# Hybrid transformer block: sparse, convolutional and memory branches, Strassen feed-forward

A Trainium2 kernel in Tile, and a series of changes to it. Each change is traced through the code, then its result is given.

The kernel runs one block over 1024 tokens in eight row tiles: a projected compressed, selected and windowed attention branch with a gated convolution, a memory attention stage, and a feed-forward with matrix blocks multiplied by a Strassen scheme. Most fp32 operands are split into two F32R parts and multiplied by two or three matmuls in PSUM; ScalarE and VectorE empty the banks, and with GpSimd they normalise and apply the softmax. Intermediate results pass through DRAM tiles such as x1_d, x2_d and hid_d. Pools with a fixed number of slots per tag hold the SBUF and PSUM tiles; a tile takes its slot at its first write and gives it back after its last reader. Semaphores generated from the recorded reads and writes order the engines, so slot counts decide how far one stage may run ahead of another.

## The inputs

The reference program's inputs, by name, type and shape:

~~~text
x: float32 [1, 1024, 1024]
mem: float32 [1, 256, 1024]
rel_bias: float32 [8, 32]
norms: float32 [1, 6, 1024]
mem_norm: float32 [1, 1024]
gn_nsa: float32 [1, 512]
gn_conv: float32 [1, 512]
w_in: float32 [1, 1024, 2840]
w_out: float32 [1, 1024, 1024]
cmp_pe: float32 [1, 32, 64]
cmp_k_w1: float32 [1, 2048, 128]
cmp_k_w2: float32 [1, 128, 64]
cmp_v_w1: float32 [1, 2048, 128]
cmp_v_w2: float32 [1, 128, 64]
conv_w: float32 [1, 3, 512]
mem_wq: float32 [1, 1024, 256]
mem_wkv: float32 [1, 1024, 512]
mem_wo: float32 [1, 256, 1024]
ffn_wg: float32 [1, 1024, 2816]
ffn_wu: float32 [1, 1024, 2816]
ffn_wd: float32 [1, 2816, 1024]
~~~

## The kernel

This version passes the check below. Parts that the changes do not touch are left out, as marked.

~~~python
from contextlib import ExitStack
import numpy as np
import concourse.bass as bass
import concourse.tile as tile
from concourse import mybir
from concourse._compat import with_exitstack
F32 = mybir.dt.float32
F32R = mybir.dt.float32r
AF = mybir.ActivationFunctionType
OP = mybir.AluOpType
AX = mybir.AxisListType
PSUM = bass.MemoryType.PSUM
DRAM = bass.MemoryType.DRAM
P = 128
D = 1024
S = 1024
NT = S // P
KT = D // P
H = 8
G = 2
DH = 64
NBLK = 16
NEG = -1e30
EPS = 1e-6
FH = 2816
FT = FH // P
MEMN = 256
MH = 4
BUCKET_START = [0, 1, 2, 3, 4, 5, 6, 7, 8, 9, 10, 11, 12, 13, 14, 15, 16, 19, 21, 24, 27, 31,
                35, 40, 46, 52, 59, 67, 77, 87, 99, 113]
C_Q, C_KC, C_VC, C_KS, C_VS, C_KW, C_VW, C_GL, C_CB, C_CC, C_CX = (
    0, 512, 640, 768, 896, 1024, 1152, 1280, 1304, 1816, 2328)
def _bucket(d):
    return int(np.searchsorted(np.asarray(BUCKET_START), d, side="right")) - 1
# ... lines 35 to 56 left out
def hymba_kernel(ctx: ExitStack, tc: tile.TileContext, a, out: bass.AP):
    nc = tc.nc
    V, A, Gp, T, Y = nc.vector, nc.scalar, nc.gpsimd, nc.tensor, nc.sync
    def pool(st, name, bufs=1, side="left", space=None):
        kw = {"space": space} if space is not None else {"side": side}
        if space is not DRAM:
            kw["reuse_waits"] = "tile"
        return st.enter_context(tc.tile_pool(name=name, bufs=bufs, **kw))
    def f(t):
        return t.bitcast(F32)
    def dram(name, shape, dt=F32):
        return dpool.tile(shape, dt, name=name)
    def bcast_rows(ap, n):
        return bass.AP(tensor=ap.tensor, offset=ap.offset, ap=[[0, P], [1, n]])
# ... lines 71 to 74 left out
    ident = const.tile([P, P], F32, name="ident")
    Y.dma_start(ident, a["ident"])
    cols = const.tile([P, 44], F32, name="cols")
    ones = const.tile([P, P], F32, name="ones")
    Gp.memset(ones, 1.0)
    def gain(pl, ap, name):
        t = pl.tile([P, D], F32, name=name, bufs=1)
        Y.dma_start(t, bcast_rows(ap, D))
        return t
    def rsqrt(pl, ssq, n, w, name):
        v = pl.tile([P, w], F32, name=name + "v")
        V.tensor_scalar(v, ssq, -0.5 / n, -0.5 * EPS, op0=OP.mult, op1=OP.add)
        y = pl.tile([P, w], F32, name=name + "y")
        A.activation(y, v, AF.Ln, scale=-2.0)
        A.activation(y, y, AF.Exp, scale=-0.5)
        if w == 1:
            V.scalar_tensor_tensor(v, y, v, y, op0=OP.mult, op1=OP.mult)
        else:
            V.tensor_tensor(v, v, y, OP.mult)
            V.tensor_tensor(v, v, y, OP.mult)
        V.scalar_tensor_tensor(y, v, 1.5, y, op0=OP.add, op1=OP.mult)
        return y
    def split(hi, lo, src, lo_eng=None):
        A.activation(hi, src, AF.Copy)
        (lo_eng or V).tensor_tensor(lo, src, f(hi), OP.subtract)
    def mm3(ps, lh, ll, rh, rl, start, stop):
        T.matmul(ps, lh, rh, start=start, stop=False)
        T.matmul(ps, lh, rl, start=False, stop=False)
        T.matmul(ps, ll, rh, start=False, stop=stop)
    def pre_norm(pl, x_t, g_t, n=D):
        junk = pl.tile([P, n], F32, name="h")
        ssq = small.tile([P, 1], F32, name="ssq")
        A.activation(junk, x_t, AF.Square, accum_out=ssq)
        r = rsqrt(small, ssq, n, 1, "pre")
        V.scalar_tensor_tensor(junk, x_t, r, g_t, op0=OP.mult, op1=OP.mult)
        return junk
    def transpose_split(psp, h, hi, lo, tok):
        for c in range(2):
            ps = psp.tile([P, 4, P], F32, name="tr") if psp is not None else bank("t", (P, 4, P))
            for k in range(4):
                T.transpose(ps[:, k, :], h[:, (4 * c + k) * P:(4 * c + k + 1) * P], ident)
            split(hi[:, 4 * c:4 * c + 4, tok], lo[:, 4 * c:4 * c + 4, tok], ps)
    def transpose_copy(psp, h, dst, tok):
        for c in range(2):
            ps = psp.tile([P, 4, P], F32, name="tr") if psp is not None else bank("t", (P, 4, P))
            for k in range(4):
                T.transpose(ps[:, k, :], h[:, (4 * c + k) * P:(4 * c + k + 1) * P], ident)
            A.activation(dst[:, 4 * c:4 * c + 4, tok], ps, AF.Copy)
    def post_norm(pl, ps, x_t, g_t):
        junk = pl.tile([P, D], F32, name="h")
        ssq = small.tile([P, 1], F32, name="ssq")
        A.activation(junk, ps, AF.Square, accum_out=ssq)
        r = rsqrt(small, ssq, D, 1, "post")
        V.scalar_tensor_tensor(junk, ps, r, g_t, op0=OP.mult, op1=OP.mult)
        V.tensor_tensor(x_t, x_t, junk, OP.add)
    def load_w(pl, src, n=P, name="w", kt=KT, lo_eng=None, bufs=None):
        raw = pl.tile([P, kt, n], F32, name=name + "r", bufs=bufs)
        Y.dma_start(raw, src.rearrange("(k p) c -> p k c", p=P))
        hi = pl.tile([P, kt, n], F32R, name=name + "h", bufs=bufs)
        lo = pl.tile([P, kt, n], F32R, name=name + "l", bufs=bufs)
        split(hi, lo, raw, lo_eng or Gp)
        return hi, lo
    w_in, norms = a["w_in"], a["norms"]
    ORD = list(range(NT))
# ... lines 139 to 147 left out
    vst = at.tile([P, NT, 2, G, P], F32R, name="vst")
    gates = at.tile([P, NT, H, 3], F32, name="gates")
    kcst = at.tile([P, G, DH], F32R, name="kcst")
    vcs = at.tile([DH, G, DH], F32, name="vcs")
    ct = at.tile([P, H, 120], F32, name="ct")
    rc = at.tile([P, NT], F32, name="rc")
    addc = at.tile([P, 4, NBLK], F32, name="addc")
# ... lines 155 to 157 left out
    with ExitStack() as st:
        hp = pool(st, "hT", side="right")
        hh = hp.tile([P, KT, S], F32R, name="hh")
        hl = hp.tile([P, KT, S], F32R, name="hl")
        pmm = pool(st, "pmm", bufs=4, space=PSUM)
        ptr = pool(st, "ptr", bufs=2, space=PSUM)
        with ExitStack() as s2:
# ... lines 165 to 167 left out
            wvr = wvp.tile([P, KT, vg], F32, name="wvr")
            g0 = gain(wvp, norms[0, 0], "g0")
            xs = []
            for i in range(NT):
                x_t = xp.tile([P, D], F32, name="x")
# ... lines 173 to 180 left out
                if i == 1:
                    wvh = wvp.tile([P, KT, vg], F32R, name="wvh")
                    wvl = wvp.tile([P, KT, vg], F32R, name="wvl")
                    split(wvh, wvl, wvr, Gp)
            cin = wvp.tile([44, P], F32, name="cin")
# ... lines 186 to 190 left out
            ps = ptr.tile([P, 44], F32, name="tr")
            T.transpose(ps, cin, ident[:44, :44])
            V.tensor_copy(cols, ps)
            for i in range(NT):
                tok = slice(i * P, (i + 1) * P)
                ps = pmm.tile([P, vg], F32, name="mm")
# ... lines 197 to 214 left out
        def prep_step():
            if prep_done:
                Gp.dma_start(*prep_done.pop())
            if prep_live:
                raw, sc, dst = prep_live.pop()
                hl_ = prp.tile([P, 2, D], F32R, name="phl", bufs=2)
# ... lines 221 to 230 left out
            if prep_q:
                src, sc, dst = prep_q.pop(0)
                raw = prp.tile([P, D], F32, name="praw")
                Y.dma_start(raw.rearrange("p (k c) -> p k c", k=KT) if len(src.shape) == 3 else raw, src)
                prep_live.append((raw, sc, dst))
        def proj_t(c0, post):
            wh, wl = load_w(wst, w_in[0, :, c0:c0 + P])
            prep_n[0] += 1
            if prep_n[0] % 2 == 0:
                prep_step()
            pss = [pmm.tile([P, 512], F32, name="mm") for _ in range(2)]
            for k in range(KT):
                for n in range(2):
                    tok = slice(n * 512, (n + 1) * 512)
                    mm3(pss[n], wh[:, k, :], wl[:, k, :], hh[:, k, tok], hl[:, k, tok], k == 0, k == KT - 1)
            for n in range(2):
                post(n, pss[n], slice(n * 512, (n + 1) * 512))
        with ExitStack() as s2:
            cp = pool(s2, "conv", side="right")
            for c in range(4):
                cct = cp.tile([P, S], F32, name="cct")
                u = cp.tile([P, S + 2], F32, name="u")
                y = cp.tile([P, S], F32, name="y")
                oc = cp.tile([P, S], F32, name="oc")
                V.memset(u[:, 0:2], 0.0)
                def post_cc(n, ps, tok):
                    A.activation(cct[:, tok], ps, AF.Copy)
                def post_cx(n, ps, tok):
                    V.tensor_tensor(u[:, n * 512 + 2:n * 512 + 514], ps, cct[:, tok], OP.mult)
                def post_cb(n, ps, tok):
                    V.tensor_tensor(oc[:, tok], ps, y[:, tok], OP.mult)
# ... lines 262 to 268 left out
                ocs = cp.tile([P, 2, S], F32R, name="ocs", bufs=2)
# ... lines 270 to 273 left out
                if c == 0:
                    sqc = prp.tile([P, S], F32, name="sqc")
# ... lines 276 to 279 left out
        def conv_stat():
            ps = ptr.tile([P, NT], F32, name="tr")
            for i in range(NT):
                T.matmul(ps[:, i:i + 1], sqc[:, i * P:(i + 1) * P], ones[:, 0:1], start=True, stop=True)
            V.tensor_copy(rc, rsqrt(prp, ps, 512, NT, "gc"))
        with ExitStack() as s2:
            cp = pool(s2, "cmp", side="right")
            peT = cols[:, 28:44]
            w2k = cp.tile([P, 2, DH], F32, name="w2k")
            w2v = cp.tile([P, DH], F32, name="w2v")
# ... lines 290 to 293 left out
            def cmp_proj(kind, c0, w1n):
                w1 = cp.tile([P, 16, P], F32, name="w1")
                Y.dma_start(w1, a[w1n][0].rearrange("(c q) e -> q c e", q=P))
                xc = cp.tile([P, G, S + 32], F32, name="xc")
# ... lines 298 to 300 left out
                def post_x(n, ps, tok):
                    for g in range(G):
                        A.activation(xc[0:64, g, tok], ps[g * 64:(g + 1) * 64, :], AF.Copy)
                        lo = 1 if n == 0 else 0
                        V.tensor_copy(xc[64:P, g, n * 512 - 1 + lo:n * 512 + 511], ps[g * 64:(g + 1) * 64, lo:])
                proj_t(c0, post_x)
                st_c[kind] = (w1, xc)
            def cmp_hidden(kind):
                w1, xc = st_c[kind]
                ph = ptr.tile([P, G, 65], F32, name="tr")
# ... lines 311 to 314 left out
                pb = cp.tile([P, 1], F32, name="pb")
                V.tensor_copy(pb, ph[:, 0, 64:65])
                hx = cp.tile([P, G, 64], F32, name="hx")
                ht = cp.tile([P, G, 64], F32, name="ht")
# ... lines 319 to 327 left out
            def cmp_out(kind):
                hx = st_c[kind]
                if kind == "k":
                    pk = ptr.tile([P, G, 64], F32, name="tr")
# ... lines 332 to 336 left out
                else:
                    pk = ptr.tile([DH, G, DH], F32, name="tr")
# ... lines 339 to 341 left out
            def proj_q(c):
                g = c // 2
                rg = slice(g * 64, g * 64 + 64)
                qt = cp.tile([P, 2, S], F32R, name="qt")
                ql = cp.tile([P, 2, S], F32R, name="ql")
                def post_q(n, ps, tok):
                    for j in range(2):
                        r, o = slice(j * 64, j * 64 + 64), slice(64 - j * 64, P - j * 64)
                        A.activation(qt[r, j, tok], ps[r, :], AF.Copy, scale=0.125)
                        A.activation(qt[o, j, tok], ps[r, :], AF.Copy, scale=0.125)
                        V.scalar_tensor_tensor(ql[rg, j, tok], ps[r, :], 0.125, f(qt[r, j, tok]),
                                               op0=OP.mult, op1=OP.subtract)
# ... lines 354 to 356 left out
            rb = cp.tile([H, 32], F32, name="rb")
            Y.dma_start(rb, a["rel_bias"])
            oh = cp.tile([33, 512], F32, name="oh")
            Y.dma_start(oh, a["oh"])
            ohc = cp.tile([33, 16, P], F32, name="ohc")
            Y.dma_start(ohc.rearrange("p m q -> p (m q)"), a["ohc"])
            rbs = cp.tile([H, 32], F32, name="rbs")
            V.tensor_scalar(rbs, rb, rb[:, 31:32], None, op0=OP.subtract)
            rbT = cp.tile([33, H], F32, name="rbT")
            V.memset(rbT[32:33, :], NEG)
            rbB = cp.tile([33, H, P], F32, name="rbB")
            def tables():
                ps = ptr.tile([32, H], F32, name="tr")
# ... lines 370 to 372 left out
                ps = ptr.tile([P, 16, H], F32, name="tr")
# ... lines 374 to 378 left out
                for h in range(H):
                    ps = ptr.tile([P, 512], F32, name="tr")
                    T.matmul(ps, rbB[:, h, :], oh, start=True, stop=True)
                    tb = cp.tile([P, 512], F32, name="tb", bufs=2)
# ... lines 383 to 393 left out
            gm = prp.tile([P, D], F32, name="praw")
            Y.dma_start(gm, bcast_rows(a["mem_norm"][0], D))
            mx, mh = (prp.tile([P, 2, D], F32, name="phl", bufs=2) for _ in range(2))
# ... lines 397 to 401 left out
            for i in range(2):
                ssq = small.tile([P, 1], F32, name="ssq")
# ... lines 404 to 408 left out
        kst = {br: kp.tile([P, G, S], F32R, name="k" + br) for br in ("s", "w")}
        ap1 = pool(at_stack, "ap1")
        wb = ap1.tile([P, H, 384], F32, name="wb")
        Y.dma_start(wb, bass.AP(tensor=tab_d.tensor, offset=tab_d.offset + 127,
                                ap=[[511, P], [P * 512, H], [1, 384]]))
        zb = ap1.tile([P, NBLK], F32, name="zb")
        Gp.memset(zb, 0.0)
        def proj_k(br, c0):
            def post_k(n, ps, tok):
                for g in range(G):
                    r, o = slice(g * 64, g * 64 + 64), slice(64 - g * 64, P - g * 64)
                    split(kst[br][r, g, tok], kst[br][o, g, tok], ps[r, :])
            proj_t(c0, post_k)
        with ExitStack() as s2:
            mk = pool(s2, "mkv", side="right", bufs=2)
            wkv = a["mem_wkv"]
            mth = mk.tile([P, KT, MEMN], F32R, name="mth", bufs=1)
            mtl = mk.tile([P, KT, MEMN], F32R, name="mtl", bufs=1)
            wvh = mk.tile([P, KT, MEMN], F32R, name="wvh", bufs=1)
            wvl = mk.tile([P, KT, MEMN], F32R, name="wvl", bufs=1)
            kk = mk.tile([P, 2, MH, MEMN], F32R, name="kk", bufs=1)
            raw = prp.tile([P, KT, MEMN], F32, name="phl", bufs=2)
# ... lines 431 to 435 left out
            for c in range(2):
                wh, wl = load_w(wst, wkv[0, :, c * P:(c + 1) * P])
                ps = pmm.tile([P, MEMN], F32, name="mm")
# ... lines 439 to 446 left out
            for mt in range(2):
                m = slice(mt * P, (mt + 1) * P)
                ps = pmm.tile([P, MH, DH], F32, name="mm")
# ... lines 450 to 452 left out
                vv = mk.tile([P, MH, P], F32R, name="vv", bufs=1)
# ... lines 454 to 461 left out
    gn = mp.tile([P, NT], F32, name="gn", bufs=1)
    def big_tile():
        return big.tile([P, 4, 512], F32, name="big")
    wos = {}
    def load_wo(k):
        wos[k] = t = big_tile().bitcast(F32R)
        for n in range(2):
            raw = ap2.tile([P, 512], F32, name="wraw")
            Y.dma_start(raw, a["w_out"][0, k * P:(k + 1) * P, n * 512:(n + 1) * 512])
            if k >= 4:
                split(t[:, n, :], t[:, 2 + n, :], raw, Gp)
            else:
                col = cols[:, 12 + k:13 + k]
                A.activation(t[:, n, :], raw, AF.Copy, scale=col)
                V.scalar_tensor_tensor(t[:, 2 + n, :], raw, col, f(t[:, n, :]), op0=OP.mult, op1=OP.subtract)
    ap2 = pool(at_stack, "ap2", bufs=2)
    with ExitStack() as st:
        ap3 = pool(st, "ap3", bufs=3, side="right")
        pss = pool(st, "pss", bufs=3, space=PSUM)
        pst = pool(st, "pst", bufs=3, space=PSUM)
        psf = pool(st, "psf", bufs=1, space=PSUM)
        pso = pool(st, "pso", bufs=1, space=PSUM)
        def cmp_stage(i):
            qi = ap2.tile([P, H + 4, P], F32R, name="qi")
            Gp.dma_start(qi, q_d[:, :, i * P:(i + 1) * P])
            pg2 = [pss.tile([P, 4, DH], F32, name="s") for _ in range(G)]
            for h in range(H):
                r = slice(h // 4 * 64, h // 4 * 64 + 64)
                ps = pg2[h // 4][:, h % 4, :]
                T.matmul(ps, qi[:, h, :], kcst[:, h // 4, :], start=True, stop=False)
                T.matmul(ps, qi[r, H + h % 4, :], kcst[r, h // 4, :], start=False, stop=True)
            pc = ap2.tile([P, H, DH], F32, name="pc")
            nm = ap2.tile([P, H], F32, name="cnm")
            sm = ap2.tile([P, H], F32, name="csm")
            o = 56 - 8 * i
            for h in range(H):
                V.tensor_tensor_reduce(out=pc[:, h, :], in0=pg2[h // 4][:, h % 4, :], in1=ct[:, h, o:o + 64], scale=-1.0,
                                       scalar=1e20, op0=OP.add, op1=OP.min, accum_out=nm[:, h:h + 1])
            Gp.tensor_tensor(pc, nm.unsqueeze(2).broadcast_to([P, H, DH]), pc, OP.subtract)
            A.activation(pc, pc, AF.Exp)
            V.tensor_reduce(sm, pc, axis=AX.X, op=OP.add)
            V.tensor_scalar(sm, sm, 1e-30, None, op0=OP.max)
            V.reciprocal(sm, sm)
            Gp.tensor_tensor(pc, pc, sm.unsqueeze(2).broadcast_to([P, H, DH]), OP.mult)
            mb = None
            if i >= 4:
                ph = ap2.tile([P, G, DH], F32, name="ph")
                V.tensor_reduce(ph, pc.rearrange("p (g j) n -> p g n j", g=G), axis=AX.X, op=OP.add)
                sc = ap2.tile([P, G, NBLK], F32, name="sc")
                p4 = ph.rearrange("p g (j s) -> p g j s", s=4)
                V.tensor_reduce(sc, p4[:, :, :, 0:3], axis=AX.X, op=OP.add)
                V.scalar_tensor_tensor(sc, p4[:, :, :, 3], 0.5, sc, op0=OP.mult, op1=OP.add)
                V.scalar_tensor_tensor(sc[:, :, 1:], p4[:, :, 0:15, 3], 0.5, sc[:, :, 1:], op0=OP.mult, op1=OP.add)
                V.tensor_tensor(sc, sc, addc[:, i - 4, :].unsqueeze(1).broadcast_to([P, G, NBLK]), OP.add)
                mb = ap2.tile([P, G, NBLK], F32, name="mb")
                m8 = ap2.tile([P, G, 8], F32, name="m8")
                for g in range(G):
                    V.max(m8[:, g, :], sc[:, g, :])
                    V.match_replace(mb[:, g, :], m8[:, g, :], sc[:, g, :], -3e38)
                V.tensor_scalar(mb, mb, -2.9e38, NEG, op0=OP.is_gt, op1=OP.mult)
            Gp.tensor_tensor(pc, pc, gates[:, i, :, 0].unsqueeze(2).broadcast_to([P, H, DH]), OP.mult)
            return qi, pc, mb
        def near_stage(i, g, mb):
            if mb is None:
                return None
            nt = ap2.tile([P, 4, 4, 64], F32, name="nt")
            Gp.tensor_tensor(nt, wb[:, 4 * g:4 * g + 4, P:384].rearrange("p h (b e) -> p h b e", e=64),
                             mb[:, g, 2 * i - 2:2 * i + 2].unsqueeze(1).unsqueeze(3).broadcast_to([P, 4, 4, 64]),
                             OP.add)
            return nt
        def soft_stage(i, h0, qi, mb, nt):
            g = h0 // 4
            W = (i + 1) * P
            nl = max(0, i - 1) * P
            w0 = max(0, i - 2)
            WW = (i + 1 - w0) * P
            psel = ap3.tile([P, 2, S], F32, name="psel")
            pwin = ap3.tile([P, 2, 384], F32, name="pwin")
            nm = ap3.tile([P, 2, 2], F32, name="nm")
            sm = ap3.tile([P, 2, 2], F32, name="sm")
            far_b = mb[:, g, :] if mb is not None else zb
            gr = slice(g * 64, g * 64 + 64)
            def qk(br, h, c0, w):
                ps = pss.tile([P, 512], F32, name="s")
                T.matmul(ps[:, :w], qi[:, h, :], kst[br][:, g, c0:c0 + w], start=True, stop=False)
                T.matmul(ps[:, :w], qi[gr, H + h % 4, :], kst[br][gr, g, c0:c0 + w], start=False, stop=True)
                return ps
# ... lines 549 to 557 left out
                def ttr(dst, src, tab):
                    nonlocal first
                    V.tensor_tensor_reduce(out=dst, in0=src, in1=tab, scale=-1.0,
                                           scalar=1e20 if first else nm[:, 0, j:j + 1],
                                           op0=OP.add, op1=OP.min, accum_out=nm[:, 0, j:j + 1])
                    first = False
# ... lines 564 to 589 left out
        def pv_stage(i, h0, pc, psel, pwin, w0):
            g = h0 // 4
            po = pso.tile([P, 2, P], F32, name="o")
            pof = po.rearrange("p h q -> p (h q)")
            ps = pst.tile([DH, 2, P], F32, name="t")
            for j in range(2):
                T.transpose(ps[:, j, :], pc[:, h0 + j, :], ident)
            ptc = ap3.tile([DH, 2, P], F32, name="ptc")
            A.activation(ptc, ps, AF.Copy)
            units = [(pwin, 1, kt, kt - w0) for kt in range(w0, i + 1)] + [(psel, 0, kt, kt) for kt in range(i + 1)]
            for u in range(0, len(units), 2):
                pair = units[u:u + 2]
                n = len(pair)
                ps = pst.tile([P, 2, 2, P], F32, name="t")
# ... lines 604 to 606 left out
                th = ap3.tile([P, 2, 2, P], F32R, name="pth")
                tl = ap3.tile([P, 2, 2, P], F32R, name="ptl")
# ... lines 609 to 616 left out
            if h0 == 0:
                ons[i] = ap2.tile([P, 4, P], F32, name="on")
            tmp = ap2.tile([64, 2, P], F32, name="otmp", bufs=1)
# ... lines 620 to 628 left out
        SKEW = 2
        FILL = [4, 6, 8, 10, 13, 16, 16, 16, 16]
        def run_soft(n):
            if n >= len(tasks):
                return
            i, h0 = tasks[n]
            g = h0 // 4
            qi, pc, mb = cmps[i]
            if h0 % 4 == 0:
                nts[i, g] = near_stage(i, g, mb)
            soft[n] = soft_stage(i, h0, qi, mb, nts[i, g])
            nx = ORD.index(i) + 1
            if h0 == 2 and nx < NT:
                cmps[ORD[nx]] = cmp_stage(ORD[nx])
        oct_ = {}
        def fill(m):
# ... lines 645 to 647 left out
            if n == 0:
                mhl = ap2.tile([P, 2, 4, P], F32R, name="mhl", bufs=1)
# ... lines 650 to 653 left out
            ps = psf.tile([P, 512], F32, name="f")
# ... lines 655 to 657 left out
            stg = ap2.tile([P, 512], F32, name="stg", bufs=1)
# ... lines 659 to 666 left out
        for n, (i, h0) in enumerate(tasks):
            run_soft(n + SKEW)
            pv_stage(i, h0, cmps[i][1], *soft.pop(n))
            if h0 == H - 2:
                sq = ap2.tile([P, 4, P], F32, name="sq", bufs=1)
                A.activation(sq, ons[i], AF.Square)
                pn = psf.tile([P, 1], F32, name="f")
# ... lines 674 to 683 left out
    HALF = [slice(ORD[4 * n] // 4 * 512, ORD[4 * n] // 4 * 512 + 512) for n in range(2)]
# ... lines 685 to 691 left out
    BK = {"p": 2, "t": 2, "s": 2, "o": 2}
    pm = pool(early, "psm", bufs=2, space=PSUM)
    def bank(tag, shape=(P, 512)):
        return pm.tile(list(shape), F32, name=tag, bufs=BK[tag])
    wm = [lb.tile([P, 2, D], F32R, name=f"wm{k}") for k in range(2)]
    g3 = lb.tile([P, D], F32, name="g3")
    g4 = lb.tile([P, D], F32, name="g4")
    wq = [em.tile([P, 2, KT, P], F32R, name=f"wq{c}") for c in range(2)]
    g1 = em.tile([P, D], F32, name="g1")
    kmh = lt.tile([P, MH, MEMN], F32R, name="kmh", bufs=1)
    kml = lt.tile([P, MH, MEMN], F32R, name="kml", bufs=1)
    vm = lt.tile([P, 2, MH, P], F32R, name="vm", bufs=1)
    h3 = {}
    ld, mrg, prj, hs, h2, qms, prs, oms, pws, h4, r2 = ({} for _ in range(11))
    def tok_of(n):
        return slice(ORD[n] * P, (ORD[n] + 1) * P)
    def u_consts():
        for c in range(2):
            Gp.dma_start(wq[c].rearrange("p x k c -> p x (k c)"), wq_d[c])
        for t, src in ((kmh, km_d[:, 0]), (kml, km_d[:, 1]), (vm, vm_d), (wm[0], wm_d[0]), (wm[1], wm_d[1])):
            Gp.dma_start(t, src)
        Y.dma_start(g3, bcast_rows(norms[0, 3], D))
        Y.dma_start(g4, bcast_rows(norms[0, 4], D))
    def u_load(n):
        on = mp.tile([P, 4, P], F32, name="on")
        Y.dma_start(on, on_d[ORD[n]])
        pt = em.tile([P, D], F32, name="pt", bufs=2)
        Y.dma_start(pt, pc_d[ORD[n]])
        x_t = lb.tile([P, D], F32, name="x", bufs=3)
        Y.dma_start(x_t, a["x"][0, tok_of(n), :])
        ld[n] = on, pt, x_t
    def u_merge(n):
        on = ld[n][0]
        mh = mp.tile([P, 4, P], F32R, name="mh")
        ml = mp.tile([P, 4, P], F32R, name="ml")
        split(mh, ml, on)
        mrg[n] = mh, ml
    def u_proj(n):
        mh, ml = mrg.pop(n)
        prj[n] = [bank("p") for _ in range(2)]
        for c in range(2):
            for k in range(4):
                w = wos[k]
                mm3(prj[n][c], mh[:, k, :], ml[:, k, :], w[:, c, :], w[:, 2 + c, :], k == 0, k == 3)
    def norm(x_t, junk):
        ssq = small.tile([P, 1], F32, name="ssq")
        A.activation(junk, x_t, AF.Square, accum_out=ssq)
        return rsqrt(small, ssq, D, 1, "rn")
    def u_post(n):
        _, pt, x_t = ld.pop(n)
        y = lb.tile([P, D], F32, name="h", bufs=1)
        r = gn[:, ORD[n]:ORD[n] + 1]
        for c, ps in enumerate(prj.pop(n)):
            cc = slice(c * 512, c * 512 + 512)
            V.scalar_tensor_tensor(y[:, cc], ps, r, pt[:, cc], op0=OP.mult, op1=OP.add)
        r = norm(y, pt)
        V.scalar_tensor_tensor(y, y, r, g1, op0=OP.mult, op1=OP.mult)
        V.tensor_tensor(x_t[:, 0:640], x_t[:, 0:640], y[:, 0:640], OP.add)
        Gp.tensor_tensor(x_t[:, 640:D], x_t[:, 640:D], y[:, 640:D], OP.add)
        Y.dma_start(x1_d[tok_of(n), :], x_t)
        hs[n] = x_t
        ssq = small.tile([P, 1], F32, name="ssq")
        A.activation(y, x_t, AF.Square, accum_out=ssq)
        r2[n] = rsqrt(lb, ssq, D, 1, f"q{n}")
    def u_h2(n):
        g, t = divmod(n, 2)
        if t == 0:
            h2[g] = (em.tile([P, KT, 2 * P], F32R, name="h2h"), em.tile([P, KT, 2 * P], F32R, name="h2l"))
        transpose_split(None, hs.pop(n), *h2[g], slice(t * P, (t + 1) * P))
    def u_q(g):
        pq = bank("p", (P, 2, 2 * P))
        hh_, hl_ = h2.pop(g)
        for c in range(2):
            for k in range(KT):
                mm3(pq[:, c, :], wq[c][:, 0, k, :], wq[c][:, 1, k, :], hh_[:, k, :], hl_[:, k, :], k == 0, k == KT - 1)
        qm = lt.tile([P, MH, 2 * P], F32R, name="qm", bufs=1)
        for c in range(2):
            for j in range(2):
                r, o = slice(j * 64, j * 64 + 64), slice(64 - j * 64, P - j * 64)
                A.activation(qm[r, 2 * c + j, :], pq[r, c, :], AF.Copy, scale=0.125)
                V.scalar_tensor_tensor(qm[o, 2 * c + j, :], pq[r, c, :], 0.125, f(qm[r, 2 * c + j, :]),
                                       op0=OP.mult, op1=OP.subtract)
        qms[g] = qm
    def u_soft(n):
        g, t = divmod(n, 2)
        qm, tok = qms[g], slice(t * P, (t + 1) * P)
        nm = small.tile([P, MH], F32, name="mnm")
        sm = small.tile([P, MH], F32, name="msm")
        pr = lt.tile([P, MH, MEMN], F32, name="pr", bufs=3)
        for h0 in range(0, MH, 2):
            ps = bank("s", (P, 2, MEMN))
            for j in range(2):
                T.matmul(ps[:, j, :], qm[:, h0 + j, tok], kmh[:, h0 + j, :], start=True, stop=False)
                T.matmul(ps[:, j, :], qm[:, h0 + j, tok], kml[:, h0 + j, :], start=False, stop=True)
            V.tensor_reduce(nm[:, h0:h0 + 2], ps, axis=AX.X, op=OP.max, negate=True)
            V.tensor_scalar(nm[:, h0:h0 + 2], nm[:, h0:h0 + 2], r2[n], None, op0=OP.mult)
            for j in range(2):
                h = h0 + j
                A.activation(pr[:, h, :], ps[:, j, :], AF.Exp, bias=nm[:, h:h + 1], scale=r2[n],
                             accum_out=sm[:, h:h + 1])
        V.reciprocal(sm, sm)
        for h in range(MH):
            (V if h % 2 else Gp).tensor_scalar(pr[:, h, :], pr[:, h, :], sm[:, h:h + 1], 1.0,
                                               op0=OP.mult, op1=OP.mult)
        prs[n] = pr
    def u_pv(g, hp):
        if hp == 0:
            oms[g] = lt.tile([P, 2, 2 * P], F32, name="om", bufs=1)
        om = oms[g]
        po = bank("o", (P, 2, 2 * P))
        for j in range(2):
            h = 2 * hp + j
            pt = bank("t", (P, 2, 2, P))
            for mt in range(2):
                for t in range(2):
                    T.transpose(pt[:, mt, t, :], prs[2 * g + t][:, h, mt * P:(mt + 1) * P], ident)
            th = lt.tile([P, 2, 2 * P], F32R, name="pth")
            tl = lt.tile([P, 2, 2 * P], F32R, name="ptl")
            split(th.rearrange("p m q -> p (m q)"), tl.rearrange("p m q -> p (m q)"),
                  pt.rearrange("p m t q -> p (m t q)"))
            for mt in range(2):
                T.matmul(po[:, j, :], vm[:, mt, h, :], th[:, mt, :], start=mt == 0, stop=False)
                T.matmul(po[:, j, :], vm[:, mt, h, :], tl[:, mt, :], start=False, stop=mt == 1)
        tmp = lt.tile([64, 2, 2 * P], F32, name="otmp", bufs=1)
        A.activation(tmp, po[64:P], AF.Copy)
        for j in range(2):
            V.tensor_tensor(om[j * 64:j * 64 + 64, hp, :], po[0:64, j, :], tmp[:, j, :], OP.add)
        if hp == 1:
            omh = lb.tile([P, 2, 2 * P], F32R, name="omh")
            oml = lb.tile([P, 2, 2 * P], F32R, name="oml")
            split(omh, oml, om)
            oms[g] = (omh, oml)
    def u_out(n):
        g, t = divmod(n, 2)
        loc = slice(t * P, (t + 1) * P)
        omh, oml = oms[g]
        x_t = lb.tile([P, D], F32, name="xr", bufs=2)
        Y.dma_start(x_t, x1_d[tok_of(n), :])
        ps = [bank("o") for _ in range(2)]
        for c in range(2):
            for k in range(2):
                cc = slice(c * 512, (c + 1) * 512)
                mm3(ps[c], omh[:, k, loc], oml[:, k, loc], wm[k][:, 0, cc], wm[k][:, 1, cc], k == 0, k == 1)
        pws[n] = ps, x_t
    def u_fin(n):
        ps, x_t = pws.pop(n)
        y = lb.tile([P, D], F32, name="h2", bufs=2)
        ssq = small.tile([P, 2], F32, name="ssq2")
        for c in range(2):
            A.activation(y[:, c * 512:c * 512 + 512], ps[c], AF.Square, accum_out=ssq[:, c:c + 1])
        V.tensor_tensor(ssq[:, 0:1], ssq[:, 0:1], ssq[:, 1:2], OP.add)
        r = rsqrt(small, ssq[:, 0:1], D, 1, "rn")
        for c in range(2):
            cc = slice(c * 512, c * 512 + 512)
            V.scalar_tensor_tensor(y[:, cc], ps[c], r, g3[:, cc], op0=OP.mult, op1=OP.mult)
        V.tensor_tensor(x_t[:, 0:640], x_t[:, 0:640], y[:, 0:640], OP.add)
        Gp.tensor_tensor(x_t[:, 640:D], x_t[:, 640:D], y[:, 640:D], OP.add)
        Y.dma_start(x2_d[tok_of(n), :], x_t)
        r = norm(x_t, y)
        V.scalar_tensor_tensor(y, x_t, r, g4, op0=OP.mult, op1=OP.mult)
        h4[n] = y
    def u_h3(n):
        half, t = divmod(n, 4)
        if t == 0:
            h3[half] = [big_tile(), big_tile()]
        y = h4.pop(n)
        for c in range(2):
            ps = bank("t", (P, 4, P))
            for k in range(4):
                T.transpose(ps[:, k, :], y[:, (4 * c + k) * P:(4 * c + k + 1) * P], ident)
            A.activation(h3[half][c][:, :, t * P:(t + 1) * P], ps, AF.Copy)
    units = {"L": u_load, "M": u_merge, "P": u_proj, "N": u_post, "X": u_h2, "Q": u_q, "S": u_soft,
             "V": lambda m: u_pv(*divmod(m, 2)), "O": u_out, "F": u_fin, "Z": u_h3}
    def run(text):
        for w in text.split():
            units[w[0]](int(w[1:]))
    Y.dma_start(g1, bcast_rows(norms[0, 1], D))
    def front(g):
        for n in (2 * g, 2 * g + 1):
            run(f"L{n} M{n} P{n} N{n}")
    def query(g):
        run(f"X{2 * g} X{2 * g + 1} Q{g}")
# ... lines 874 to 880 left out
    for g in range(4):
# ... lines 882 to 892 left out
        run(f"Z{a_} Z{b_}")
    early.close()
    mp_stack.close()
    HF = FT // 2
    pg = pool(ctx, "pg", bufs=8, space=PSUM)
    hid_d = [dram(f"hid_d{j}", [P, S]) for j in range(FT)]
    ta, tb = HALF
    with ExitStack() as st:
        ffs = pool(st, "ffs", bufs=5, side="right")
        bp = pool(st, "ffb")
        sp1 = pool(st, "ffo", bufs=2)
        bop = {}
        def put_b(nm, src, eng):
            hi, lo = (big_tile().bitcast(F32R) if nm + x in ("B21h", "B21l", "T4l", "B22l") else
                      bp.tile([P, 4, 512], F32R, name=nm + x) for x in "hl")
            for k in range(4):
                split(hi[:, k, :], lo[:, k, :], src[:, k, :], eng)
            bop[nm] = hi, lo
        (a0, a1), (b0, b1) = h3[0], h3[1]
        put_b("B11", a0, V)
        put_b("B21", a1, V)
        def build_t():
            hi = bp.tile([P, 4, 512], F32R, name="T2h")
            lo = bp.tile([P, 4, 512], F32R, name="T2l")
            for k in range(4):
                x0, x1, x2, x3 = a0[:, k, :], b0[:, k, :], a1[:, k, :], b1[:, k, :]
                V.tensor_tensor(x0, x1, x0, OP.subtract)
                tmp = ffs.tile([P, 512], F32, name="raw", bufs=10)
                V.tensor_tensor(tmp, x3, x0, OP.subtract)
                split(hi[:, k, :], lo[:, k, :], tmp, V)
                Gp.tensor_tensor(x1, x3, x1, OP.subtract)
                Gp.tensor_tensor(x2, x2, tmp, OP.subtract)
            bop["T2"] = hi, lo
            put_b("T3", b0, V)
            put_b("T1", a0, V)
            put_b("T4", a1, V)
            put_b("B22", b1, Gp)
        def ff_prod(src, nm, eng):
            ps = pg.tile([P, 512], F32, name="m")
            hi = ffs.tile([P, 4, P], F32R, name="ah")
            lo = ffs.tile([P, 4, P], F32R, name="al")
            split(hi, lo, src, eng)
            bh, bl = bop[nm]
            for k in range(4):
                mm3(ps, hi[:, k, :], lo[:, k, :], bh[:, k, :], bl[:, k, :], k == 0, k == 3)
            return ps
        GU = (("g", "ffn_wg"), ("u", "ffn_wu"))
        for j in range(HF):
            t, raw = {}, {}
            s1 = sp1.tile([P, S], F32, name="sg", bufs=3)
            s2 = sp1.tile([P, S], F32, name="sg", bufs=3)
            for w, wn in GU:
                for q, (c, k0) in {"11": (j, 0), "12": (j, 4), "21": (j + HF, 0), "22": (j + HF, 4)}.items():
                    r = ffs.tile([P, 4, P], F32, name="raw", bufs=10)
                    Y.dma_start(r, a[wn][0, k0 * P:(k0 + 4) * P, c * P:(c + 1) * P].rearrange("(k p) c -> p k c", p=P))
                    raw[w, q] = r
            def put(w, dst, src0, src1):
                if w == "g":
                    V.tensor_tensor(dst, src0, src1, OP.add)
                    A.activation(dst, dst, AF.Silu)
                else:
                    tmp = sp1.tile([P, 512], F32, name="tmp")
                    V.tensor_tensor(tmp, src0, src1, OP.add)
                    Gp.tensor_tensor(dst, dst, tmp, OP.mult)
            for w, _ in GU:
                m = ff_prod(raw[w, "11"], "B11", V)
                t[w, 1] = sp1.tile([P, 512], F32, name="t1")
# ... lines 960 to 962 left out
            if j == 0:
                build_t()
                late = pool(st, "ffl", bufs=2)
            for w, _ in GU:
                s3 = late.tile([P, 4, P], F32, name="s3")
# ... lines 968 to 975 left out
            for w, _ in GU:
                m = ff_prod(t[w, "s3"], "T3", V)
                t[w, 3] = late.tile([P, 512], F32, name="t3")
                V.tensor_tensor(t[w, 3], t[w, 1], m, OP.add)
            for w, _ in GU:
                m = ff_prod(raw[w, "21"], "T1", V)
                put(w, s2[:, tb], m, t[w, 3])
                V.tensor_tensor(t[w, 1], t[w, 1], m, OP.add)
            for w, _ in GU:
                put(w, s2[:, ta], ff_prod(raw[w, "22"], "T4", V), t[w, 3])
            for w, _ in GU:
                put(w, s1[:, tb], ff_prod(raw[w, "12"], "B22", V), t[w, 1])
            Y.dma_start(hid_d[j], s1)
            Y.dma_start(hid_d[j + HF], s2)
    big_stack.close()
    A.preload_act_table_set("natural_log_exp_and_others")
    with ExitStack() as st:
        qp = pool(st, "dq", bufs=48, side="right")
        sp = pool(st, "ds", bufs=3)
        q2 = pool(st, "dr", bufs=30)
        add, sub = OP.add, OP.subtract
        lo, hi = slice(0, 512), slice(512, D)
        def quad(pl=qp):
            return pl.tile([P, 512], F32, name="q")
        def load_a(f0, c, pl=qp):
            r = []
            for j in range(HF):
                r.append(quad(pl))
                Y.dma_start(r[-1], hid_d[f0 + j][:, c])
            return r
        def load_b(f0, c, pl=qp):
            r = []
            for j in range(HF):
                r.append(quad(pl))
                Y.dma_start(r[-1], a["ffn_wd"][0, (f0 + j) * P:(f0 + j + 1) * P, c])
            return r
        def d_prod(fa, fb):
            ps = [pg.tile([P, 512], F32, name="m") for _ in range(4)]
            for j in range(HF):
                ah = sp.tile([P, 512], F32R, name="ah")
                al = sp.tile([P, 512], F32R, name="al")
                split(ah, al, fa(j))
                bh = sp.tile([P, 512], F32R, name="bh")
                bl = sp.tile([P, 512], F32R, name="bl")
                split(bh, bl, fb(j))
                for p in range(4):
                    c = slice(p * P, (p + 1) * P)
                    mm3(ps[p], ah[:, c], al[:, c], bh, bl, j == 0, j == HF - 1)
            return ps
        def comb(x, y, op, out=None, eng=Gp):
            def g(j):
                o = sp.tile([P, 512], F32, name="cb") if out is None else out[j]
                eng.tensor_tensor(o, x[j], y[j], op)
                return o
            return g
        def plain(x):
            return lambda j: x[j]
        def emit(x, ps, dst):
            for p in range(4):
                V.tensor_tensor(dst[p], x[p], ps[p], add)
        b11, a11 = [], []
        for j in range(HF):
            b11.append(quad())
            Y.dma_start(b11[j], a["ffn_wd"][0, j * P:(j + 1) * P, lo])
            a11.append(quad())
            Y.dma_start(a11[j], hid_d[j][:, HALF[0]])
        m = d_prod(plain(a11), plain(b11))
        t1 = [quad() for _ in range(4)]
        for p in range(4):
            A.activation(t1[p], m[p], AF.Copy)
        b21, a12 = load_b(HF, lo), load_a(HF, HALF[0])
        m = d_prod(plain(a12), plain(b21))
        c11 = [quad(q2) for _ in range(4)]
        emit(t1, m, c11)
        b12, a21, b22 = load_b(0, hi, q2), load_a(0, HALF[1]), load_b(HF, hi)
        m = d_prod(comb(a11, a21, sub), comb(b22, b12, sub, out=b12))
        t3 = [quad(q2) for _ in range(4)]
        for p in range(4):
            A.activation(t3[p], m[p], AF.Copy)
        a22 = load_a(HF, HALF[1], q2)
        def s2(j):
            V.tensor_tensor(a21[j], a21[j], a22[j], add)
            V.tensor_tensor(a11[j], a21[j], a11[j], sub)
            return a11[j]
        m = d_prod(s2, comb(b12, b11, add, out=b12))
        for p in range(4):
            V.tensor_tensor(t1[p], t1[p], m[p], add)
            V.tensor_tensor(t3[p], t3[p], t1[p], add)
        m = d_prod(plain(a21), comb(b22, b12, sub))
        c22 = [quad() for _ in range(4)]
        emit(t3, m, c22)
        emit(t1, m, t1)
        b21, a12 = load_b(HF, lo), load_a(HF, HALF[0], q2)
        m = d_prod(plain(a22), comb(b21, b12, sub, out=b21))
        emit(t3, m, t3)
        g5 = [quad(q2), quad(q2)]
        for n, c in enumerate((lo, hi)):
            Y.dma_start(g5[n], bcast_rows(norms[0, 5][c], 512))
        m = d_prod(comb(a12, a11, sub, out=a12), plain(b22))
        emit(t1, m, t1)
        for t0, parts in ((HALF[1].start, (t3, c22)), (HALF[0].start, (c11, t1))):
            for p in range(4):
                row = slice(t0 + p * P, t0 + (p + 1) * P)
                ssq = small.tile([P, 2], F32, name="ssq2")
                jk = sp.tile([P, 512], F32, name="cb")
                for n in range(2):
                    A.activation(jk, parts[n][p], AF.Square, accum_out=ssq[:, n:n + 1])
                V.tensor_tensor(ssq[:, 0:1], ssq[:, 0:1], ssq[:, 1:2], add)
                r = rsqrt(small, ssq[:, 0:1], D, 1, "fin")
                for n, c in enumerate((lo, hi)):
                    x_t, y = quad(), parts[n][p]
                    Y.dma_start(x_t, x2_d[row, c])
                    V.scalar_tensor_tensor(y, y, r, g5[n], op0=OP.mult, op1=OP.mult)
                    V.tensor_tensor(y, y, x_t, add)
                    Y.dma_start(out[0, row, c], y)
_INS = ['x', 'mem', 'rel_bias', 'norms', 'mem_norm', 'gn_nsa', 'gn_conv', 'w_in', 'w_out', 'cmp_pe',
        'cmp_k_w1', 'cmp_k_w2', 'cmp_v_w1', 'cmp_v_w2', 'conv_w', 'mem_wq', 'mem_wkv', 'mem_wo',
        'ffn_wg', 'ffn_wu', 'ffn_wd']
def kernel(**inputs):
    import concourse.bacc as _bacc
    import concourse.tile as _tile
    from concourse.bass_utils import run_bass_kernel_spmd as _run
    nc = _bacc.Bacc("TRN2", target_bir_lowering=False, num_devices=1)
    arrays, args = {}, {}
    data = {name: np.ascontiguousarray(inputs[name]) for name in _INS}
    data.update(shape_constants())
    for name, v in data.items():
        arrays[f"in_{name}_dram"] = v
        args[name] = nc.dram_tensor(f"in_{name}_dram", v.shape, mybir.dt.from_np(v.dtype), kind="ExternalInput").ap()
    o = nc.dram_tensor("out_0_dram", (1, S, D), F32, kind="ExternalOutput").ap()
    with _tile.TileContext(nc, schedule_with_timeline_sim=True) as tc:
        hymba_kernel(tc, args, o)
    r = _run(nc, [arrays], core_ids=[0])
    return r.results[0]["out_0_dram"]
~~~

## The check

Each version is built for the chip and then run in the instruction-level simulator with its race detector on. The run must end, and the outputs must be finite and agree with the reference within bounds. A version can fail by a data race (a PSUM bank conflict among them), a semaphore race, a deadlock, NaN or inf, wrong values, a read of memory that it has not written, or a refusal by the build. The simulator fills memory that was never written with NaN and refuses most reads of bytes that still belong to an earlier tile. Tile gives a tile its slot at its first write; tiles of one tag take their slots in the order in which the code first writes them, while other ready work may be reordered; a deadlock over slots is found when the kernel is built.

## Change 1, to the kernel above

~~~diff
--- before.py
+++ after.py
@@ -759,7 +759,7 @@
             h2[g] = (em.tile([P, KT, 2 * P], F32R, name="h2h"), em.tile([P, KT, 2 * P], F32R, name="h2l"))
         transpose_split(None, hs.pop(n), *h2[g], slice(t * P, (t + 1) * P))
     def u_q(g):
-        pq = bank("p", (P, 2, 2 * P))
+        pq = bank("s", (P, 2, 2 * P))
         hh_, hl_ = h2.pop(g)
         for c in range(2):
             for k in range(KT):
@@ -903,7 +903,7 @@
         sp1 = pool(st, "ffo", bufs=2)
         bop = {}
         def put_b(nm, src, eng):
-            hi, lo = (big_tile().bitcast(F32R) if nm + x in ("B21h", "B21l", "T4l", "B22l") else
+            hi, lo = (big_tile().bitcast(F32R) if nm + x in ("T1l", "T3l", "T4l", "B22l") else
                       bp.tile([P, 4, 512], F32R, name=nm + x) for x in "hl")
             for k in range(4):
                 split(hi[:, k, :], lo[:, k, :], src[:, k, :], eng)
@@ -925,8 +925,8 @@
             bop["T2"] = hi, lo
             put_b("T3", b0, V)
             put_b("T1", a0, V)
+            put_b("B22", b1, V)
             put_b("T4", a1, V)
-            put_b("B22", b1, Gp)
         def ff_prod(src, nm, eng):
             ps = pg.tile([P, 512], F32, name="m")
             hi = ffs.tile([P, 4, P], F32R, name="ah")
@@ -962,6 +962,9 @@
                 put(w, s1[:, ta], ff_prod(raw[w, "12"], "B21", Gp), t[w, 1])
             if j == 0:
                 build_t()
+                pre = [big_tile() for _ in range(2)]
+                for n in range(8):
+                    Y.dma_start(pre[n // 4][:, n % 4, :], a["ffn_wd"][0, n * P:(n + 1) * P, 0:512])
                 late = pool(st, "ffl", bufs=2)
             for w, _ in GU:
                 s3 = late.tile([P, 4, P], F32, name="s3")
@@ -987,16 +990,21 @@
                 put(w, s1[:, tb], ff_prod(raw[w, "12"], "B22", V), t[w, 1])
             Y.dma_start(hid_d[j], s1)
             Y.dma_start(hid_d[j + HF], s2)
-    big_stack.close()
     A.preload_act_table_set("natural_log_exp_and_others")
     with ExitStack() as st:
-        qp = pool(st, "dq", bufs=48, side="right")
+        qp = pool(st, "dq", bufs=26, side="right")
         sp = pool(st, "ds", bufs=3)
         q2 = pool(st, "dr", bufs=30)
+        spare = []
+        def quad4():
+            if not spare:
+                t = big_tile()
+                spare.extend(t[:, n, :] for n in range(4))
+            return spare.pop(0)
         add, sub = OP.add, OP.subtract
         lo, hi = slice(0, 512), slice(512, D)
         def quad(pl=qp):
-            return pl.tile([P, 512], F32, name="q")
+            return quad4() if pl is big else pl.tile([P, 512], F32, name="q")
         def load_a(f0, c, pl=qp):
             r = []
             for j in range(HF):
@@ -1009,35 +1017,37 @@
                 r.append(quad(pl))
                 Y.dma_start(r[-1], a["ffn_wd"][0, (f0 + j) * P:(f0 + j + 1) * P, c])
             return r
-        def d_prod(fa, fb):
-            ps = [pg.tile([P, 512], F32, name="m") for _ in range(4)]
+        def d_prod(fa, fb, rows=range(4)):
+            ps = {p: pg.tile([P, 512], F32, name="m") for p in rows}
+            cols_ = slice(rows[0] * P, (rows[-1] + 1) * P)
             for j in range(HF):
                 ah = sp.tile([P, 512], F32R, name="ah")
                 al = sp.tile([P, 512], F32R, name="al")
-                split(ah, al, fa(j))
+                split(ah[:, cols_], al[:, cols_], fa(j, cols_))
                 bh = sp.tile([P, 512], F32R, name="bh")
                 bl = sp.tile([P, 512], F32R, name="bl")
-                split(bh, bl, fb(j))
-                for p in range(4):
+                split(bh, bl, fb(j, lo))
+                for p in rows:
                     c = slice(p * P, (p + 1) * P)
                     mm3(ps[p], ah[:, c], al[:, c], bh, bl, j == 0, j == HF - 1)
             return ps
         def comb(x, y, op, out=None, eng=Gp):
-            def g(j):
+            def g(j, c):
                 o = sp.tile([P, 512], F32, name="cb") if out is None else out[j]
-                eng.tensor_tensor(o, x[j], y[j], op)
-                return o
+                eng.tensor_tensor(o[:, c], x[j][:, c], y[j][:, c], op)
+                return o[:, c]
             return g
         def plain(x):
-            return lambda j: x[j]
+            return lambda j, c: x[j][:, c]
         def emit(x, ps, dst):
             for p in range(4):
                 V.tensor_tensor(dst[p], x[p], ps[p], add)
-        b11, a11 = [], []
+        b11, a11 = [pre[n // 4][:, n % 4, :] for n in range(8)], []
         for j in range(HF):
-            b11.append(quad())
-            Y.dma_start(b11[j], a["ffn_wd"][0, j * P:(j + 1) * P, lo])
-            a11.append(quad())
+            if j >= 8:
+                b11.append(quad(big))
+                Y.dma_start(b11[j], a["ffn_wd"][0, j * P:(j + 1) * P, lo])
+            a11.append(quad(big))
             Y.dma_start(a11[j], hid_d[j][:, HALF[0]])
         m = d_prod(plain(a11), plain(b11))
         t1 = [quad() for _ in range(4)]
@@ -1048,16 +1058,17 @@
         c11 = [quad(q2) for _ in range(4)]
         emit(t1, m, c11)
         b12, a21, b22 = load_b(0, hi, q2), load_a(0, HALF[1]), load_b(HF, hi)
-        m = d_prod(comb(a11, a21, sub), comb(b22, b12, sub, out=b12))
+        m = d_prod(comb(a11, a21, sub, eng=V), comb(b22, b12, sub, out=b12))
         t3 = [quad(q2) for _ in range(4)]
         for p in range(4):
             A.activation(t3[p], m[p], AF.Copy)
         a22 = load_a(HF, HALF[1], q2)
-        def s2(j):
+        def s2(j, _):
             V.tensor_tensor(a21[j], a21[j], a22[j], add)
             V.tensor_tensor(a11[j], a21[j], a11[j], sub)
             return a11[j]
         m = d_prod(s2, comb(b12, b11, add, out=b12))
+        b21 = load_b(HF, lo)
         for p in range(4):
             V.tensor_tensor(t1[p], t1[p], m[p], add)
             V.tensor_tensor(t3[p], t3[p], t1[p], add)
~~~

The change moves pq to bank s, reassigns big tiles, prefetches weights into pre, keeps big open for the down projection, shrinks qp to 26 slots and adds a b21 load. Two things are to be checked: whether every big_tile() finds a slot whose last reader does not wait on it, and whether 26 slots of qp serve its tiles in first-write order with the added load.

Six tiles of big stood side by side before build_t: a0, a1, b0, b1 and the two halves of B21. Beside the four there now stand T3l and T1l. put_b reads b0, a0, b1 and a1 for the last time in the order T3, T1, B22, T4. The slots of b0 and a0 serve B22l and T4l, those of b1 and a1 serve the two pre tiles. The end of the loop over j frees the four operands, and 11 quarters of a11 with 3 of b11 need four tiles beside the two of pre: six again.

In qp, t1 takes 4 and b21 with a12 take 22 of 26. Their product frees 22 for a21 and b22. The added b21 takes the slots of a21, freed by `m = d_prod(plain(a21), comb(b22, b12, sub))`, which reads no b21. No line reads that load, so its slots fall free and c22 takes 4. The second b21 finds 26 − 4 − 11 − 4 = 7, and step j of its product frees block j for a later one. pq fills one 2 KB bank of s, leaving u_soft the other.

Verdict: it passes the check.

Result: the version passed the check.

## Change 2, to the kernel above

~~~diff
--- before.py
+++ after.py
@@ -962,6 +962,9 @@
                 put(w, s1[:, ta], ff_prod(raw[w, "12"], "B21", Gp), t[w, 1])
             if j == 0:
                 build_t()
+                pre = [big_tile() for _ in range(2)]
+                for n in range(8):
+                    Y.dma_start(pre[n // 4][:, n % 4, :], a["ffn_wd"][0, n * P:(n + 1) * P, 0:512])
                 late = pool(st, "ffl", bufs=2)
             for w, _ in GU:
                 s3 = late.tile([P, 4, P], F32, name="s3")
@@ -987,12 +990,17 @@
                 put(w, s1[:, tb], ff_prod(raw[w, "12"], "B22", V), t[w, 1])
             Y.dma_start(hid_d[j], s1)
             Y.dma_start(hid_d[j + HF], s2)
-    big_stack.close()
     A.preload_act_table_set("natural_log_exp_and_others")
     with ExitStack() as st:
-        qp = pool(st, "dq", bufs=48, side="right")
+        qp = pool(st, "dq", bufs=26, side="right")
         sp = pool(st, "ds", bufs=3)
         q2 = pool(st, "dr", bufs=30)
+        spare = []
+        def quad4():
+            if not spare:
+                t = big_tile()
+                spare.extend(t[:, n, :] for n in range(4))
+            return spare.pop(0)
         add, sub = OP.add, OP.subtract
         lo, hi = slice(0, 512), slice(512, D)
         def quad(pl=qp):
~~~

The change prefetches eight blocks of ffn_wd into two pre tiles, keeps the big pool open, cuts qp from 48 to 26 slots and defines quad4. Two things are to be checked: whether the two pre tiles get slots of big beside the operands put_b placed there, and whether 26 slots of qp suffice for b11, a11, t1, b21 and a12 in first-write order.

build_t reads b0, a0, a1 and b1 for the last time in `put_b("T3", b0, V)`, `put_b("T1", a0, V)`, `put_b("T4", a1, V)` and `put_b("B22", b1, Gp)`. Four slots of big come free, T4l and B22l take two of them, and the two pre tiles take the others; B21h and B21l keep theirs. No line reads pre and no line calls quad4, so this place holds.

In qp the first writes are b11 (11 tiles), a11 (11) and t1 (4): 26 of 26. The next is b21[0], written by `load_b(HF, lo)`, and it must wait for a release. b11[j] has its last reader in `comb(b12, b11, add, out=b12)`. That sum reads b12[j] after `comb(b22, b12, sub, out=b12)` has rewritten it from b22[j], and b22 is a tile of qp first written after b21 and a12. a11[j] is read until `comb(a12, a11, sub, out=a12)`, after s2 has updated it from a21[j], again a later tile of qp. t1 is read in the final loop. b21 waits for one of the 26 holders to be released, and each holder waits for b21 or for tiles behind it: a deadlock.

Verdict: it deadlocks.

Result: the version deadlocked.

~~~text
DeadlockException: Deadlock detected!
Tile q_11788 (needed by I-11789, InstDMACopy from kernel.py::1018) is waiting for a slot of tag 'q' (without tag= or offset=, a tile's tag is its name) of pool 'dq' (bufs=26); all of that tag's slots are held by q_11512, q_11514, q_11516, q_11518, q_11520, q_11522, q_11524, q_11526, q_11528, q_11530, q_11532, q_11534, q_11536, q_11538, q_11540, q_11542, q_11544, q_11546, q_11548, q_11550, q_11552, q_11554, q_11780, q_11781, q_11782, q_11783.
If the tiles on a line above must be live at the same time, raise bufs= for their tag or give some of them another tag.
  line 1114, in kernel: with _tile.TileContext(nc, schedule_with_timeline_sim=True) as tc:
~~~

## Change 3, on top of change 1

~~~diff
--- before.py
+++ after.py
@@ -1076,29 +1076,35 @@
         c22 = [quad() for _ in range(4)]
         emit(t3, m, c22)
         emit(t1, m, t1)
-        b21, a12 = load_b(HF, lo), load_a(HF, HALF[0], q2)
+        a12 = load_a(HF, HALF[0], q2)
         m = d_prod(plain(a22), comb(b21, b12, sub, out=b21))
         emit(t3, m, t3)
         g5 = [quad(q2), quad(q2)]
         for n, c in enumerate((lo, hi)):
             Y.dma_start(g5[n], bcast_rows(norms[0, 5][c], 512))
-        m = d_prod(comb(a12, a11, sub, out=a12), plain(b22))
-        emit(t1, m, t1)
-        for t0, parts in ((HALF[1].start, (t3, c22)), (HALF[0].start, (c11, t1))):
-            for p in range(4):
-                row = slice(t0 + p * P, t0 + (p + 1) * P)
-                ssq = small.tile([P, 2], F32, name="ssq2")
-                jk = sp.tile([P, 512], F32, name="cb")
-                for n in range(2):
-                    A.activation(jk, parts[n][p], AF.Square, accum_out=ssq[:, n:n + 1])
-                V.tensor_tensor(ssq[:, 0:1], ssq[:, 0:1], ssq[:, 1:2], add)
-                r = rsqrt(small, ssq[:, 0:1], D, 1, "fin")
-                for n, c in enumerate((lo, hi)):
-                    x_t, y = quad(), parts[n][p]
-                    Y.dma_start(x_t, x2_d[row, c])
-                    V.scalar_tensor_tensor(y, y, r, g5[n], op0=OP.mult, op1=OP.mult)
-                    V.tensor_tensor(y, y, x_t, add)
-                    Y.dma_start(out[0, row, c], y)
+        def finish(t0, p, parts, m=None):
+            row = slice(t0 + p * P, t0 + (p + 1) * P)
+            ssq = small.tile([P, 2], F32, name="ssq2")
+            jk = sp.tile([P, 512], F32, name="jk", bufs=1)
+            xs = []
+            for n, c in enumerate((lo, hi)):
+                xs.append(quad())
+                Y.dma_start(xs[n], x2_d[row, c])
+                if n == 1 and m is not None:
+                    V.tensor_tensor(parts[1][p], parts[1][p], m, add)
+                A.activation(jk, parts[n][p], AF.Square, accum_out=ssq[:, n:n + 1])
+                Gp.tensor_tensor(parts[n][p], parts[n][p], g5[n], OP.mult)
+            V.tensor_tensor(ssq[:, 0:1], ssq[:, 0:1], ssq[:, 1:2], add)
+            r = rsqrt(small, ssq[:, 0:1], D, 1, "fin")
+            for n, c in enumerate((lo, hi)):
+                V.scalar_tensor_tensor(xs[n], parts[n][p], r, xs[n], op0=OP.mult, op1=add)
+                Y.dma_start(out[0, row, c], xs[n])
+        m = d_prod(comb(a12, a11, sub), plain(b22), (0, 1))
+        for p in range(4):
+            finish(HALF[1].start, p, (t3, c22))
+        m.update(d_prod(comb(a12, a11, sub), plain(b22), (2, 3)))
+        for p in range(4):
+            finish(HALF[0].start, p, (c11, t1), m[p])
 _INS = ['x', 'mem', 'rel_bias', 'norms', 'mem_norm', 'gn_nsa', 'gn_conv', 'w_in', 'w_out', 'cmp_pe',
         'cmp_k_w1', 'cmp_k_w2', 'cmp_v_w1', 'cmp_v_w2', 'conv_w', 'mem_wq', 'mem_wkv', 'mem_wo',
         'ffn_wg', 'ffn_wu', 'ffn_wd']
~~~

The change uses the early b21 load, splits the last product into two row pairs, and moves the final normalisation into a function finish. Two things are to be checked: whether c22 can get slots of qp while t1, b22 and b21 hold theirs, and whether each d_prod call with rows writes every column of ah and al that its mm3 calls read.

When emit writes c22, qp holds t1 (4), b22 (11) and b21 (11), 26 of 26, b21 having entered the slots that a21 left step by step. c22 waits. The product `d_prod(plain(a22), comb(b21, b12, sub, out=b21))` reads a22, b21 and b12, none of which depends on c22, and its four banks of pg fit beside the four of the waiting m. Its step j is the last reader of b21[j], so it hands c22 four slots. In q2, c11, b12, t3 and a22 take 4 + 11 + 4 + 11 = 30 of 30, and this product frees b12 and a22 for a12 and g5.

For rows (0, 1) cols_ is columns 0 to 256, and mm3 reads exactly the blocks 0 to 128 and 128 to 256; for (2, 3) both are 256 to 512. comb without out leaves a12 and a11 unchanged for the second call, and `m.update` gives finish all four keys. finish squares parts before Gp multiplies them by g5, and t1[p] receives m[p] before its square.

Verdict: it passes the check.

Result: the version passed the check.

## Change 4, on top of change 3

~~~diff
--- before.py
+++ after.py
@@ -994,7 +994,7 @@
     with ExitStack() as st:
         qp = pool(st, "dq", bufs=26, side="right")
         sp = pool(st, "ds", bufs=3)
-        q2 = pool(st, "dr", bufs=30)
+        q2 = pool(st, "dr", bufs=29)
         spare = []
         def quad4():
             if not spare:
@@ -1085,7 +1085,7 @@
         def finish(t0, p, parts, m=None):
             row = slice(t0 + p * P, t0 + (p + 1) * P)
             ssq = small.tile([P, 2], F32, name="ssq2")
-            jk = sp.tile([P, 512], F32, name="jk", bufs=1)
+            jk = sp.tile([P, 512], F32, name="jk", bufs=2)
             xs = []
             for n, c in enumerate((lo, hi)):
                 xs.append(quad())
~~~

The change takes one slot from q2, leaving 29, and gives the scratch tile jk in finish a second buffer. Two things are to be checked: whether sp with the second jk buffer fits in SBUF beside the other open pools, and whether 29 slots of q2 let c11, b12, t3 and a22 be written in order without a wait on a later reader.

A slot of either tag is one [P, 512] F32 tile, 2 KB per partition. q2 gives up one and jk gains one, and both pools are open over the same lines, so the bytes in SBUF stay the same. That place holds.

The first writes in q2 are c11 (4), b12 (11), t3 (4) and a22 (11): 30 tiles for 29 slots, so a22[10] waits. c11 and t3 are read until finish. b12[j] and a22[j] have their last readers in `d_prod(plain(a22), comb(b21, b12, sub, out=b21))`, which needs b21. b21 waits in qp, where t1, a21 and b22 hold 4 + 11 + 11 = 26. a21[0] is freed when `d_prod(plain(a21), comb(b22, b12, sub))` splits it into an ah tile. Tag ah is first written in code order, and the eleventh ah of `d_prod(s2, ...)` stands before that one. It is filled from s2(10), whose first line adds a22[10].

So a22[10] waits for the b21 product, that for the a21 product, that for step 10 of the s2 product, and that for a22[10]. The circle is closed and the build deadlocks.

Verdict: it deadlocks.

Result: the version deadlocked.

~~~text
DeadlockException: Deadlock detected!
Tile q_12648 (needed by I-12649, InstDMACopy from kernel.py::1018) is waiting for a slot of tag 'q' (without tag= or offset=, a tile's tag is its name) of pool 'dq' (bufs=26); all of that tag's slots are held by q_11754, q_11755, q_11756, q_11757, q_12060, q_12062, q_12064, q_12066, q_12068, q_12070, q_12072, q_12074, q_12076, q_12078, q_12080, q_12082, q_12084, q_12086, q_12088, q_12090, q_12092, q_12094, q_12096, q_12098, q_12100, q_12102.
[cut]
~~~

## Change 5, to the kernel above

~~~diff
--- before.py
+++ after.py
@@ -484,18 +484,17 @@
         def cmp_stage(i):
             qi = ap2.tile([P, H + 4, P], F32R, name="qi")
             Gp.dma_start(qi, q_d[:, :, i * P:(i + 1) * P])
-            pg2 = [pss.tile([P, 4, DH], F32, name="s") for _ in range(G)]
+            ps = pss.tile([P, H, DH], F32, name="s")
             for h in range(H):
                 r = slice(h // 4 * 64, h // 4 * 64 + 64)
-                ps = pg2[h // 4][:, h % 4, :]
-                T.matmul(ps, qi[:, h, :], kcst[:, h // 4, :], start=True, stop=False)
-                T.matmul(ps, qi[r, H + h % 4, :], kcst[r, h // 4, :], start=False, stop=True)
+                T.matmul(ps[:, h, :], qi[:, h, :], kcst[:, h // 4, :], start=True, stop=False)
+                T.matmul(ps[:, h, :], qi[r, H + h % 4, :], kcst[r, h // 4, :], start=False, stop=True)
             pc = ap2.tile([P, H, DH], F32, name="pc")
             nm = ap2.tile([P, H], F32, name="cnm")
             sm = ap2.tile([P, H], F32, name="csm")
             o = 56 - 8 * i
             for h in range(H):
-                V.tensor_tensor_reduce(out=pc[:, h, :], in0=pg2[h // 4][:, h % 4, :], in1=ct[:, h, o:o + 64], scale=-1.0,
+                V.tensor_tensor_reduce(out=pc[:, h, :], in0=ps[:, h, :], in1=ct[:, h, o:o + 64], scale=-1.0,
                                        scalar=1e20, op0=OP.add, op1=OP.min, accum_out=nm[:, h:h + 1])
             Gp.tensor_tensor(pc, nm.unsqueeze(2).broadcast_to([P, H, DH]), pc, OP.subtract)
             A.activation(pc, pc, AF.Exp)
~~~

The change replaces the two PSUM tiles of pg2 in cmp_stage with one tile ps holding the scores of all eight heads. Two things are to be checked: whether each head's start=True matmul leaves the finished sums of earlier heads in the shared bank intact, and whether matmuls using either half of the rows through r can write that one bank without colliding.

ps is [P, H, DH] in F32: 8 × 64 columns, 2 KB per partition, one whole bank. Each head's group is two matmuls, and the second, with stop=True, is issued before the next head's start=True. A start clears the written-bits of the bank, not its data, as the Trainium skill's PSUM page states, and no later matmul adds to an earlier head's columns. The finished sums stay, so the first place holds.

For heads 0 to 3, r is rows 0 to 64; for heads 4 to 7 it is rows 64 to 128. The second matmul of head 3 thus runs in the row tile at 0 and writes columns 192 to 255; that of head 4 runs in the row tile at 64 and writes columns 256 to 319. Both write all 128 partitions, hence the same four quadrants of one bank. Between them stands only head 4's full-row matmul on the same queue, with no semaphore wait. The same page says that different row tiles of one tiling mode may not write one bank and quadrant at once, that software must order them, and that four or more fp32 columns raise the collision error. Here 64 columns meet unordered: a data race on ps.

Verdict: it fails with a data race.

Result: the version failed with a data race.

~~~text
PsumBankConflict: PSUM bank conflict (core 0): PE WRITE(s_2375) and the earlier PE WRITE(s_2375) both use PSUM bank 0, partitions 0-31, and nothing orders them: the earlier instruction is PE instruction #1405 and engine PE is only synchronized with PE instructions through #1397. PSUM collision: two Tensor Engine matmuls from different row tiles (stationary operands at SBUF partitions 0 and 64, tiling mode 64x128) write the same PSUM bank quadrant (partitions 0-127 and 0-127) without ordering. The PE array runs different row tiles of one tiling mode concurrently; on trn2 this is NRT error 1004 (PSUM_COLLISION) at 4 or more fp32 columns per matmul and silently wrong sums at 1-2 columns. Order the two with a semaphore wait, or put them on different banks. (neuron-cc's scheduler fences such pairs, in a pass concourse does not run; Tile serializes the accesses to each PSUM bank.)
[cut]
~~~
